# A change to a kernel

A Trainium2 kernel in raw Bass. Each change is traced through the code before it is run; then its result is given, and at the end why.

## The inputs

From the reference program:

~~~python
D_MODEL = 1024
BATCH = 1
SEQ = 256
DEPTH = 2
DEC_BATCH = 8
DEC_SEQ = 8
PAST_LEN = 256
PAGE_SIZE = 128
N_EVEN = (DEPTH + 1) // 2
N_ODD = DEPTH // 2
MOBA_HEADS = 8
MOBA_HEAD_DIM = 64
MOBA_BLOCK = 256
MOBA_TOPK = 3
QUERY_BLOCK = 128
ROPE_THETA = 10000.0
HG_HEADS = 4
HG_DK = 128
HG_DV = 128
HG_CHUNK = 64
LRU_WIDTH = D_MODEL
LRU_HEADS = 4
LRU_BLOCK = LRU_WIDTH // LRU_HEADS
CONV_WIDTH = 4
LRU_C = 8.0
N_GROUPS = 4
EXPERTS_PER_GROUP = 4
N_EXPERTS = N_GROUPS * EXPERTS_PER_GROUP
EXPERT_TOPK = 2
EXPERT_FF = D_MODEL // 2
NORM_EPS = 1e-6
MOBA_WIDTH = MOBA_HEADS * MOBA_HEAD_DIM
HG_KEY_WIDTH = HG_HEADS * HG_DK
HG_VAL_WIDTH = HG_HEADS * HG_DV
EVEN_SPLITS = (MOBA_WIDTH, 2 * MOBA_WIDTH, 3 * MOBA_WIDTH,
               3 * MOBA_WIDTH + HG_KEY_WIDTH,
               3 * MOBA_WIDTH + 2 * HG_KEY_WIDTH,
               3 * MOBA_WIDTH + 2 * HG_KEY_WIDTH + HG_VAL_WIDTH)
EVEN_IN_WIDTH = 3 * MOBA_WIDTH + 2 * HG_KEY_WIDTH + 2 * HG_VAL_WIDTH
~~~

The reference program's inputs, by name, type and shape:

~~~text
x_prompt: float32 [1, 256, 1024]
x_sample: float32 [8, 8, 1024]
c_prompt: float32 [1, 1024]
c_sample: float32 [8, 1024]
cache_k: float32 [1, 20, 128, 8, 64]
cache_v: float32 [1, 20, 128, 8, 64]
state_hgrn: float32 [1, 8, 4, 128, 128]
state_conv: float32 [1, 8, 3, 1024]
state_lru: float32 [1, 8, 1024]
page_table: int32 [8, 2]
ada_w: float32 [2, 1024, 6144]
ada_b: float32 [2, 6144]
norm_mix: float32 [2, 1024]
norm_ffn: float32 [2, 1024]
norm_final: float32 [1024]
w_in_even: float32 [1, 1024, 3584]
w_out_even: float32 [1, 1024, 1024]
hg_lower_bounds: float32 [2, 512]
hg_norm_w: float32 [1, 128]
w_in_odd: float32 [1, 1024, 2048]
conv_w: float32 [1, 4, 1024]
conv_b: float32 [1, 1024]
lru_wa: float32 [1, 4, 256, 256]
lru_ba: float32 [1, 1024]
lru_wx: float32 [1, 4, 256, 256]
lru_bx: float32 [1, 1024]
lru_lambda: float32 [1, 1024]
w_out_odd: float32 [1, 1024, 1024]
router_group_w: float32 [2, 1024, 4]
router_group_b: float32 [2, 4]
router_expert_w: float32 [2, 1024, 16]
router_expert_b: float32 [2, 16]
moe_w1: float32 [2, 16, 1024, 512]
moe_w3: float32 [2, 16, 1024, 512]
moe_w2: float32 [2, 16, 512, 1024]
~~~

## The kernel

This version passes the check below. Parts that the changes do not touch are left out, as marked.

~~~python
from contextlib import ExitStack
import numpy as np
import concourse.bass as bass
from concourse import mybir
P = 128
D = 1024
DT = D // P
NP_TOK, NS_SEQ, S_LEN = 256, 8, 8
NS_TOK = NS_SEQ * S_LEN
T = NP_TOK + NS_TOK
NSEQ = 1 + NS_SEQ
TT = 3
TROWS = (128, 128, 64)
# ... lines 14 to 16 left out
CH = 8
# ... lines 18 to 29 left out
SLOTS = 64
PAIR = 2 * SLOTS
NPAIR = NE // 2
JOBS = NPAIR + 1
NOWHERE = 1000.0
# ... lines 35 to 44 stand in the diff
AT_ODD = AT_MOE[0] + MOE_PIECES
# ... lines 46 to 53 stand in the diff
C_NFIN = C_NFFN + 16
C_LB = C_NFIN + 8
# ... lines 56 to 58 left out
C_BA = C_CONVB + 8
C_BX = C_BA + 8
C_LAM = C_BX + 8
N_COLS = C_LAM + 8
K_ID = 0
# ... lines 64 to 68 left out
K_RANK = K_CM + 4
K_EPS = K_RANK + 4
# ... lines 71 to 77 left out
class Chain:
    def __init__(self, eng, sem):
        self.eng, self.sem, self.n, self.it, self.per = eng, sem, 0, None, 0
    def enter(self, it, per):
        self.it, self.per, self.start = it, per, self.n
    def leave(self, trips):
        assert self.n - self.start == self.per, (self.n - self.start, self.per)
        self.n, self.it = self.start + self.per * trips, None
    def __call__(self, ins):
        ins.then_inc(self.sem, 1)
        self.n += 1
        self.eng.wait_ge(self.sem, self.n if self.it is None else self.it * self.per + self.n)
def build(nc, I, O):
    ctx = ExitStack()
    with ctx:
        sems = {}
        def sem(name):
            if name not in sems:
                sems[name] = ctx.enter_context(nc.semaphore(name))
            return sems[name]
# ... lines 98 to 103 stand in the diff
        hT = sb("hT", P, DT, T)
        uT = sb("uT", P, DT, T)
        tmp = sb("tmp", P, DT, T)
# ... lines 107 to 117 stand in the diff
        most_i = sb("most_i", 1, 2, dt=mybir.dt.int32)
        pages = sb("pages", 1, 2 * NS_SEQ, dt=mybir.dt.int32)
        SCR = 24064
        scr = sb("scr", P, SCR)
        banks = ctx.enter_context(nc.psum_tensor("banks", [P, 8, 512], F32))
        ps = [banks[:, b, :] for b in range(8)]
        sadd = sb("sadd", P, 2, NS_TOK)
        def carve(at, *shape):
            n = int(np.prod(shape))
            assert at + n <= SCR, (at, n)
            v = scr[:, at:at + n]
            if len(shape) == 1:
                return v
            names = "abcd"[:len(shape)]
            return v.rearrange(f"p ({' '.join(names)}) -> p {' '.join(names)}",
                               **{c: s for c, s in zip(names, shape)})
        ident = const[:, K_ID:K_ID + P]
        B = HG * T
        prj = carve(0, 16, T)
# ... lines 137 to 158 left out
        sm = carve(14848, 2, 8)
        assert 14912 <= 12 * B
# ... lines 161 to 167 stand in the diff
        hist = carve(21120, DT, NS_SEQ, 3)
        xc = carve(5336, DT, T)
# ... lines 170 to 178 left out
        lg = carve(0, TT, 20)
# ... lines 180 to 195 left out
        yacc = carve(4864, DT, T)
        utok = carve(7424, TT, D)
# ... lines 198 to 201 left out
        def shift(s):
            l, w = s // 2, s % 2
            return mods[:, l, 24 * w:24 * w + 8, :]
        def gate(s):
            l, w = s // 2, s % 2
            return mods[:, l, 24 * w + 16:24 * w + 24, :]
        block = ctx.enter_context(nc.Block())
        @block.sync
        def _(sp):
# ... lines 211 to 216 left out
            def experts(l):
                at = AT_MOE[l]
# ... lines 219 to 233 left out
        def _(pool):
            pool.dma_start(pages[:, :], I["pages"]).then_inc(sem("pages_in"), 16)
            pool.memset(ones[:, :], 1.0).then_inc(sem("ones_ready"), 1)
            pool.wait_ge(sem("hgrn_done"), 1)
            pool.dma_start(O["hgrn"], S_END).then_inc(sem("hgrn_stored"), 16)
            pool.wait_ge(sem("pages_in"), 16)
            for b in range(NS_SEQ):
# ... lines 241 to 249 left out
                if b == 3:
                    for n, (name, src) in enumerate((("k", ktk), ("v", vtok))):
                        pool.wait_ge(sem("qkv_ev"), 6 + 3 * n)
                        pool.dma_start(O[name][0:256, :].rearrange("(t p) n -> p t n", p=P), src[:, 0:2, :])\
# ... lines 254 to 260 stand in the diff
            pool.dma_start(O["lruT"], ends).then_inc(sem("ends_stored"), 16)
            pool.dma_start(O["convT"], cst).then_inc(sem("ends_stored"), 16)
            pool.wait_ge(sem("hgrn_stored"), 16)
# ... lines 264 to 287 stand in the diff
                    e.activation(dst, src, ACT.Exp).then_inc(sem("rexp_out"), 1)
            def dense(l):
# ... lines 290 to 301 left out
            def routed(l):
# ... lines 303 to 309 left out
                for q in range(JOBS):
# ... lines 311 to 317 left out
                    if q < NPAIR:
                        e.wait_ge(sem(f"ye_ps{l}"), q + 1)
                        e.copy(ye[:, 1, :], ps[6][:, :]).then_inc(sem(f"ye_eva{l}"), 1)
            def experts(l):
# ... lines 322 to 328 stand in the diff
                with e.If(over > 0):
# ... lines 330 to 355 stand in the diff
            e.activation(stat[:, 16:24], ps[7][:, 0:8], ACT.Sqrt, bias=const[:, K_EPS:K_EPS + 1], scale=1.0 / P)\
                .then_inc(sem("orms_ready"), 1)
            e.activation(stat[0:64, 24:28], ps[7][0:64, 8:12], ACT.Sqrt, bias=const[0:64, K_EPS:K_EPS + 1],
                         scale=1.0 / P).then_inc(sem("orms_ready"), 1)
# ... lines 360 to 372 left out
            e.activation(lsp[:, 1, :], lsp[:, 0, :], ACT.Exp, scale=-1.0).then_inc(sem("lam_out"), 1)
            for m in range(16):
                e.wait_ge(sem("lru_ready"), m + 1)
                dst, b = ((rT, C_BA), (iT, C_BX))[m // 8]
                e.activation(dst[:, m % 8, :], ps[4 + m % 4][:, 0:T], ACT.Sigmoid,
                             bias=cols[:, b + m % 8:b + m % 8 + 1]).then_inc(sem("lru_ev"), 1)
# ... lines 379 to 383 left out
            e.activation(t1, rT, ACT.Tanh, scale=-1.0).then_inc(sem("a_ready"), 1)
            e.wait_ge(sem("om_ready"), 1)
            e.activation(t1, t1, ACT.Sqrt).then_inc(sem("root_ready"), 1)
# ... lines 387 to 395 stand in the diff
            def piece(n, rounds=None):
                v = 16 * (n // RING + 1)
                pe.wait_ge(sem(f"piece_in{n % RING}"), v if rounds is None else rounds * 16 + v)
            gone = []
            def used(n):
                gone.append(n % RING)
            def give(ins, name=None):
                if name is not None:
# ... lines 404 to 475 stand in the diff
                if d >= 2:
# ... lines 477 to 518 left out
                last.then_inc(sem("inter_ps"), 1)
# ... lines 520 to 540 stand in the diff
                    last = mm(ps[7][0:rows, 4 * t + h:4 * t + h + 1], tlag[:, h, P * t:P * t + rows], ones[:, 0:1],
# ... lines 542 to 613 left out
            def sample_values(s):
# ... lines 615 to 622 left out
                pe.transpose(ps[2 + s % 2][0:64, 256:384], sc[:, s % 2, 256:320], ident).then_inc(sem("sT_ps"), 1)
# ... lines 624 to 637 left out
            def project_out(at, src, name):
                for i in range(2):
                    project(at + i, src, name, 4 * i)
# ... lines 641 to 655 stand in the diff
                    r3 = None if it is None else it * 3
# ... lines 657 to 685 left out
                    for m in range(DT):
# ... lines 687 to 689 left out
                        last = group(ps[4 + m % 3][:, 0:T],
                                     [(wab2[(at + 4 + f // 2) % RING][:, x, f % 2, P * m:P * m + P], act[:, x, f, :])
                                      for x in range(2) for f in range(FT)])
# ... lines 693 to 698 stand in the diff
                    for p in range(2):
                        pair(p, it)
# ... lines 701 to 707 left out
            def slots(l):
                for n in range(6):
                    t, d0 = n // 2, 4 * (n % 2)
                    rows = TROWS[t]
                    if n >= 4:
                        pe.wait_ge(sem("utok_ev"), 6 * l + n - 3)
                    for d in range(4):
                        last = pe.transpose(ps[n % 4][0:rows, P * d:P * d + P], uT[:, d0 + d, P * t:P * t + rows], ident)
                    last.then_inc(sem("utok_ps"), 1)
# ... lines 717 to 723 left out
            def routed(l):
                at = AT_MOE[l]
                def gather(q, half):
                    w = PAIR if q < NPAIR else SLOTS
                    if half == 0:
                        pe.wait_ge(sem(f"pick_ready{l}"), q + 1)
                        if q == 0:
                            pe.wait_ge(sem("utok_ev"), 6 * l + 6)
# ... lines 732 to 734 left out
                    for d in range(4 * half, 4 * half + 4):
                        for t in range(TT):
                            ins = mm(ps[half][:, PAIR * (d % 4):PAIR * (d % 4) + w], utok[:, t, P * d:P * d + P],
# ... lines 738 to 740 left out
                def hidden(q, i, bank, name):
                    for h in range(2):
# ... lines 743 to 749 left out
                        for kk in range(4 * h, 4 * h + 4):
                            for x in range(2):
                                ins = mm(ps[bank][SLOTS * x:SLOTS * x + SLOTS, :], xe[:, kk, SLOTS * x:SLOTS * x + SLOTS],
# ... lines 753 to 846 left out
            def experts(l):
                slots(l)
                pe.wait_ge(sem("over_ready"), l + 1)
                over = pe.value_load(over_i[0:1, 0:1], min_val=0, max_val=T)
# ... lines 851 to 857 left out
                assert gone == after
            norm(1)
# ... lines 860 to 868 stand in the diff
            for m in range(16):
# ... lines 870 to 883 left out
        def _(v):
            step = Chain(v, sem("v_step"))
            tt, ts, stt, cp = v.tensor_tensor, v.tensor_scalar, v.scalar_tensor_tensor, v.tensor_copy
            MUL, ADD, SUB, MAX, MIN, EQ, GE = ALU.mult, ALU.add, ALU.subtract, ALU.max, ALU.min, ALU.is_equal, ALU.is_ge
            def over(ap, n, axis=2):
                s = list(ap.shape)
                return ap.unsqueeze(axis).broadcast_to(s[:axis] + [n] + s[axis:])
            def bt(x):
                return x.rearrange("p (b t) -> p b t", t=S_LEN)
# ... lines 893 to 916 stand in the diff
                    src = ps[m % 4]
# ... lines 918 to 925 stand in the diff
                step(tt(rt[:, :, eq:eq + 4], rt[:, :, eq:eq + 4], over(const[:, K_RANK:K_RANK + 4], TT, 1), MUL))
                step(v.tensor_reduce(rt[:, :, c:c + 1], rt[:, :, eq:eq + 4], AX, MAX))
                step(tt(rt[:, :, oh:oh + 4], rt[:, :, eq:eq + 4], rt[:, :, c:c + 1].broadcast_to([P, TT, 4]), EQ))
            def router(l):
                if l == 0:
                    v.wait_ge(sem("kv_stored"), 64)
# ... lines 932 to 939 stand in the diff
                    last = tt(rt[:, :, 24 + 4 * g:28 + 4 * g], lg[:, :, 4 + 4 * g:8 + 4 * g],
                              rt[:, :, 20 + g:21 + g].broadcast_to([P, TT, 4]), MUL)
# ... lines 942 to 961 left out
            def slots(l):
                s = slot[:, :, 0:NE]
                v.memset(utok[64:P, 2, :], 0.0).then_inc(sem("utok_zero"), 1)
# ... lines 965 to 988 left out
            def routed(l):
# ... lines 990 to 1009 left out
                def add_out(q):
                    for d in range(DT):
                        v.wait_ge(sem(f"out_ps{l}"), DT * q + d + 1)
                        src = ps[(7, 0, 1)[d % 3]][:, 0:T]
                        ins = cp(yacc[:, d, :], src) if q == 0 else tt(yacc[:, d, :], yacc[:, d, :], src, ADD)
# ... lines 1015 to 1018 left out
                for q in range(JOBS):
# ... lines 1020 to 1036 left out
                    if q < NPAIR:
                        cp(actT, aT_in).then_inc(sem(f"actT_ev{l}"), 1)
# ... lines 1039 to 1044 left out
                    cp(ye[:, 0, :], ps[5][:, :]).then_inc(sem(f"ye_evv{l}"), 1)
# ... lines 1046 to 1048 left out
            def experts(l):
# ... lines 1050 to 1052 left out
                with v.If(full > 0):
                    dense(l)
# ... lines 1055 to 1065 stand in the diff
                    def k(x, per):
                        return x if it is None else it * (2 * per) + x
# ... lines 1068 to 1075 left out
                    for x in range(2):
                        v.wait_ge(sem(f"back_ps{l}"), k(2 * p + x + 1, 2))
                        cp(cb[:, x, :], ps[7][:, 0:T]).then_inc(sem(f"back_ev{l}"), 1)
# ... lines 1079 to 1091 left out
                    for m in range(DT):
                        v.wait_ge(sem(f"out_ps{l}"), k(DT * p + m + 1, DT))
                        tt(yacc[:, m, :], yacc[:, m, :], ps[4 + m % 3][:, 0:T], ADD).then_inc(sem(f"out_ev{l}"), 1)
# ... lines 1095 to 1097 left out
                with v.Fori(1, NPAIR // 2) as it:
                    for p in range(2):
                        pair(p, it)
            v.wait_ge(sem("cols_in"), 16)
# ... lines 1102 to 1127 stand in the diff
            v.wait_ge(sem("lb_ready"), 1)
# ... lines 1129 to 1139 left out
            def lag_out(d):
# ... lines 1141 to 1143 left out
                dst = (oB if d == 0 else tlag).rearrange("p h (c t) -> p h c t", t=CH)[:, :, :, d:CH]
# ... lines 1145 to 1174 left out
            v.wait_ge(sem("s0_in"), 16)
            def turn(t):
                rows = TROWS[t]
                v.wait_ge(sem("turn_ps"), 2 * t + 1)
                cp(ktok[0:rows, t % 2, :], ps[7][0:rows, :]).then_inc(sem("turn_ev"), 1)
# ... lines 1180 to 1205 left out
            def inter(G):
                v.wait_ge(sem("inter_ps"), G + 1)
# ... lines 1208 to 1228 stand in the diff
            for t, rows in enumerate(TROWS):
                for h in range(HG):
# ... lines 1231 to 1235 left out
            tt(mixT[:, 4:8, :], tlag, prj[:, 12:16, :], MUL).then_inc(sem("hgrn_done"), 1)
            v.wait_ge(sem("hgrn_done"), 1)
            v.memset(QX, 0.0)
            for n in range(9):
                t, rows = n % 3, TROWS[n % 3]
                v.wait_ge(sem("qkv_ps"), n + 1)
                src = ps[n % 6][0:rows, :]
                if n >= 6:
                    cp(vtok[0:rows, t, :], src).then_inc(sem("qkv_ev"), 1)
# ... lines 1245 to 1253 left out
                dst = (qtok, ktk)[n // 3][0:rows, t, :]
                tt(dst, rt1[0:rows, :], rt2[0:rows, :], ADD).then_inc(sem("qkv_ev"), 1)
# ... lines 1256 to 1295 left out
            for s in range(4):
# ... lines 1297 to 1309 left out
                cp(pT[0:64, s % 2, 256:384], ps[2 + s % 2][0:64, 256:384]).then_inc(sem("sT_ready"), 1)
# ... lines 1311 to 1328 left out
            tt(L[0], L[2], cols[:, C_LAM:C_LAM + DT], MAX).then_inc(sem("lam_in"), 1)
# ... lines 1330 to 1342 left out
                v.wait_ge(sem("conv_ready"), j + 1)
            for n in range(16):
# ... lines 1345 to 1354 stand in the diff
            v.wait_ge(sem("odd_ev"), 16)
            c = float(np.sqrt(2.0 / np.pi))
            step(tt(t1, gT, gT, MUL))
            step(ts(t1, t1, 0.044715 * c, c, MUL, ADD))
            tt(t1, t1, gT, MUL).then_inc(sem("gelu_in"), 1)
# ... lines 1360 to 1377 left out
            tt(rT, rT, over(L[5], T), MUL).then_inc(sem("loga_ready"), 1)
# ... lines 1379 to 1381 left out
            stt(t1, hs, 1.0, t1, ADD, MUL).then_inc(sem("om_ready"), 1)
# ... lines 1383 to 1400 left out
_OUTS = {"yT": (P, DT, T), "k": (T, 512), "v": (T, 512), "hgrn": (P, NSEQ, HG, P),
         "convT": (P, DT, NSEQ, 3), "lruT": (P, DT, NSEQ)}
def shape_constants():
    f = np.float32
    K = np.zeros((P, N_CONST), f)
    K[:, K_ID:K_ID + P] = np.eye(P, dtype=f)
    half = DH // 2
    inv = np.power(f(10000.0), -np.arange(half, dtype=f) / f(half)).astype(f)
    pos = np.concatenate([np.arange(NP_TOK), np.tile(PAST_PAGES * PAGE + np.arange(S_LEN), NS_SEQ)]).astype(f)
    ang = np.zeros((TT * P, half), f)
    ang[:T] = pos[:, None] * inv[None, :]
    cos, sin = np.cos(ang).astype(f), np.sin(ang).astype(f)
    for t in range(TT):
        r = slice(P * t, P * t + P)
        K[:, K_COS + DH * t:K_COS + DH * t + DH] = np.concatenate([cos[r], cos[r]], 1)
        K[:, K_SIN + DH * t:K_SIN + DH * t + DH] = np.concatenate([-sin[r], sin[r]], 1)
    row, col = np.arange(P)[:, None], np.arange(2 * P)[None, :]
    K[:, K_MP:K_MP + 128] = np.where(col[:, :P] <= row, 0, FAR)
    K[:, K_MP + 128:K_MP + 384] = np.where(col <= row + P, 0, FAR)
    e, q = np.arange(P) // 64, np.arange(P) % 8
    for s in range(4):
        key = np.arange(64)[None, :]
        ok = (key // 8 == (2 * s + e)[:, None]) & (key % 8 <= q[:, None])
        K[:, K_MS + 64 * s:K_MS + 64 * s + 64] = np.where(ok, 0, FAR)
    for c in range(4):
        K[:, K_CM + c] = (np.arange(P) // CH % 4 == c)
    K[:, K_RANK:K_RANK + 4] = [4, 3, 2, 1]
    K[:, K_EPS] = EPS
    K[:, K_TRI:K_TRI + P] = row < np.arange(P)[None, :]
    K[:, K_IOTA:K_IOTA + P] = np.arange(P)
    return K
def kernel(**a):
# ... lines 1433 to 1435 left out
    def feat(x):
        return np.ascontiguousarray(x.reshape(x.shape[0], -1, P).transpose(2, 1, 0))
    def columns(x):
        return x.reshape(-1, P).T
    def pieces(w, n):
        k = w.shape[0] // P
        return w.reshape(k, P, -1, n).transpose(2, 1, 0, 3).reshape(-1, P, k * n)
    even = pieces(a["w_in_even"][0], 512)
    def thirds(l):
        up = [a[n][l].reshape(NE, 2, 4, P, FF).transpose(0, 1, 3, 2, 4).reshape(NE, 2, P, PIECE // 2)
              for n in ("moe_w1", "moe_w3")]
        down = a["moe_w2"][l].reshape(NE, 2, 2, P, D).transpose(0, 1, 3, 2, 4).reshape(NE, 2, P, PIECE // 2)
# ... lines 1448 to 1454 stand in the diff
    cols = np.concatenate([columns(a[n]) for n in ("ada_b", "norm_mix", "norm_ffn", "norm_final", "hg_lower_bounds",
                                                   "hg_norm_w", "conv_w", "conv_b", "lru_ba", "lru_bx", "lru_lambda")], 1)
    rw = np.concatenate([a["router_group_w"], a["router_expert_w"]], 2).reshape(2, DT, P, 20).transpose(2, 0, 1, 3)
    rb = np.concatenate([a["router_group_b"], a["router_expert_b"]], 1)[None]
# ... lines 1459 to 1465 stand in the diff
        "lruT": feat(a["state_lru"][0]),
        "pages": a["page_table"].reshape(1, -1),
# ... lines 1468 to 1470 left out
    I = {k[3:]: nc.dram_tensor(k, x.shape, mybir.dt.from_np(x.dtype), kind="ExternalInput").ap() for k, x in arrays.items()}
    O = {k: nc.dram_tensor(f"out_{k}", s, F32, kind="ExternalOutput").ap() for k, s in _OUTS.items()}
# ... lines 1473 to 1484 left out
~~~

## The check

Each version is built for the chip and then run in the instruction-level simulator with its race detector on. The run must end, and the outputs must be finite and agree with the reference within bounds. A version can fail by a data race, a semaphore race, a deadlock, NaN or inf, wrong values, a read of memory that it has not written, or a refusal by the build. The simulator fills memory that was never written with NaN and refuses most reads of bytes that still belong to an earlier tile. The race detector takes semaphore waits and drains, with what follows from them, as order. Queue order serves between TensorE's matmuls and transposes, except in the row-tile case below; on another engine it does not order a compute instruction's write after an earlier compute instruction's read, whatever the distance. It also counts as data races, when nothing orders them, two engines on one PSUM bank and 32-partition quadrant, reads included; two matmuls from different row tiles of one tiling mode into one bank and quadrant; and two Pool instructions in which different Q7 cores both read or both write the same 16 partitions, the cores being counted from each operand's start partition. A wait on an engine's compute instruction covers its earlier compute instructions. Most reads of SBUF or PSUM bytes last written under another tensor's name are refused, padding included.

## Change 1, to the kernel above

~~~diff
--- before.py
+++ after.py
@@ -35,10 +35,12 @@
 PIECE = 4096
 RING = 4
 ADA_PIECES = 12
+CW = 32
 AT_ADA = 0
-AT_EVEN = ADA_PIECES
-AT_ADA1 = AT_EVEN + 4
-AT_QKV = AT_ADA1 + ADA_PIECES
+AT_EVEN = 4
+AT_BESIDE = AT_EVEN + 4
+BESIDE = 2 * ADA_PIECES - 4
+AT_QKV = AT_BESIDE + BESIDE
 AT_EVEN_OUT = AT_QKV + 3
 MOE_PIECES = 6 * NPAIR + 3
 AT_MOE = (AT_EVEN_OUT + 2, AT_EVEN_OUT + 2 + MOE_PIECES + 7)
@@ -46,8 +48,7 @@
 AT_LRU = AT_ODD + 4
 AT_ODD_OUT = AT_LRU + 1
 N_PIECES = AT_MOE[1] + MOE_PIECES
-assert AT_ODD_OUT + 2 == AT_MOE[1] and ADA_PIECES % RING == 0 and 12 % RING == 0
-ADA_BESIDE = (2, 1, 1, 1, 2, 1, 1, 1, 1, 1)
+assert AT_ODD_OUT + 2 == AT_MOE[1] and 12 % RING == 0
 C_ADAB = 0
 C_NMIX = C_ADAB + 96
 C_NFFN = C_NMIX + 16
@@ -98,6 +99,7 @@
         def sb(name, *shape, dt=F32):
             return ctx.enter_context(nc.sbuf_tensor(name, list(shape), dt))
         ring = [sb(f"ring{s}", P, PIECE) for s in range(RING)]
+        wada = [r[:, :].rearrange("p (k c n) -> p k c n", k=2, c=4) for r in ring]
         w8 = [r[:, :].rearrange("p (k n) -> p k n", k=8) for r in ring]
         wab = [r[:, :].rearrange("p (e k n) -> p e k n", e=2, k=4) for r in ring]
         wab2 = [r[:, :].rearrange("p (e f n) -> p e f n", e=2, f=2) for r in ring]
@@ -107,11 +109,11 @@
         const = sb("const", P, N_CONST)
         cols = sb("cols", P, N_COLS)
         ones = sb("ones", P, P)
-        cT = sb("cT", P, DT, NSEQ)
+        cT = sb("cT", P, DT, CW)
         mods = sb("mods", P, 2, 48, NSEQ)
         gain = sb("gain", P, 4, DT, NSEQ)
         stat = sb("stat", P, 64)
-        diag = sb("diag", P, TT, P)
+        rstd = sb("rstd", P, T)
         rw = sb("rw", P, 2, DT, 20)
         rb = sb("rb", 1, 2, 20)
         over_i = sb("over_i", 1, 1, dt=mybir.dt.int32)
@@ -161,7 +163,10 @@
         rt1 = carve(12 * B + NSEQ * 512, 512)
         rt2 = carve(12 * B + NSEQ * 512 + 512, 512)
         mixT = tmp
-        mrow = tmp[0:NSEQ, 0:4, :].rearrange("p m t -> p (m t)")[:, 0:1024].rearrange("p (b n) -> p b n", b=2)
+        mrows = [x.rearrange("p m t -> p (m t)")[:, 0:512] for x in (uT[:, 0:2, :], tmp[:, 0:2, :])]
+        sq = carve(16000, DT, T)
+        rms = carve(18560, T)
+        rcol = stat[:, 48:51]
         gT = carve(0, DT, T)
         recP = carve(2560, DT, NP_TOK + 3)
         recS = carve(4632, DT, NS_SEQ, S_LEN + 3)
@@ -254,7 +259,7 @@
                             .then_inc(sem("kv_stored"), 16)
                         pool.dma_start(O[name][256:T, :], src[0:64, 2, :]).then_inc(sem("kv_stored"), 16)
             pool.wait_ge(sem("kv_stored"), 64)
-            pool.wait_ge(sem("h_ready"), 2)
+            pool.wait_ge(sem("h_ready"), 2 * DT)
             pool.dma_start(hist, I["convT"]).then_inc(sem("hist_in"), 16)
             pool.dma_start(lru0, I["lruT"]).then_inc(sem("hist_in"), 16)
             pool.wait_ge(sem("ends_ready"), 1)
@@ -264,24 +269,28 @@
             pool.wait_ge(sem("ends_stored"), 32)
         @block.scalar
         def _(e):
-            for name, dst in (("cT", cT[:, :, :]), ("cols", cols[:, :]), ("const", const[:, :]), ("xT", hT[:, :, :]),
+            for name, dst in (("cT", cT[:, :, :]), ("xT", hT[:, :, :]), ("const", const[:, :]), ("cols", cols[:, :]),
                               ("rw", rw[:, :, :, :]), ("rb", rb[:, :, :])):
                 e.dma_start(dst, I[name]).then_inc(sem(f"{name}_in"), 16)
             e.dma_start(S_END[:, 1:NSEQ, :, :], I["s0"]).then_inc(sem("s0_in"), 16)
             def norm(n):
+                for m in range(DT):
+                    if n == 0 and m == 0:
+                        e.wait_ge(sem("xT_in"), 16)
+                    elif n >= 1:
+                        e.wait_ge(sem("h_ready"), DT * (n - 1) + m + 1)
+                    e.activation(sq[:, m, :], hT[:, m, :], ACT.Square).then_inc(sem("sq_ready"), 1)
                 if n == 0:
-                    e.wait_ge(sem("xT_in"), 16)
                     e.wait_ge(sem("const_in"), 16)
-                else:
-                    e.wait_ge(sem("h_ready"), n)
-                for c in range(2):
-                    e.activation(tmp[:, 4 * c:4 * c + 4, :], hT[:, 4 * c:4 * c + 4, :], ACT.Square)\
-                        .then_inc(sem("sq_ready"), 1)
                 e.wait_ge(sem("sumsq_ready"), n + 1)
-                e.activation(stat[:, 0:2], ps[7][:, 0:2], ACT.Sqrt, bias=const[:, K_EPS:K_EPS + 1], scale=1.0 / D)\
+                e.activation(rms, ps[7][:, 0:T], ACT.Sqrt, bias=const[:, K_EPS:K_EPS + 1], scale=1.0 / D)\
                     .then_inc(sem("rms_ready"), 1)
-                e.activation(stat[0:64, 2:3], ps[7][0:64, 2:3], ACT.Sqrt, bias=const[0:64, K_EPS:K_EPS + 1],
-                             scale=1.0 / D).then_inc(sem("rms_ready"), 1)
+            def shift_prompt():
+                e.wait_ge(sem("gain_ready"), 1)
+                e.wait_ge(sem("h_scaled"), 1)
+                for m in range(1, DT, 2):
+                    e.activation(uT[:, m, 0:NP_TOK], tmp[:, m, 0:NP_TOK], ACT.Identity, scale=gain[:, 0, m, 0:1],
+                                 bias=shift(0)[:, m, 0:1]).then_inc(sem("u_odd"), 1)
             def router(l):
                 for n, (dst, src) in enumerate(((rt[:, :, 4:8], rt[:, :, 0:4]), (rt[:, :, 41:42], rt[:, :, 40:41]))):
                     e.wait_ge(sem("rexp_in"), 2 * l + n + 1)
@@ -322,7 +331,10 @@
                 for n in range(6):
                     t, d0 = n // 2, 512 * (n % 2)
                     e.wait_ge(sem("utok_ps"), 6 * l + n + 1)
-                    e.copy(utok[0:TROWS[t], t, d0:d0 + 512], ps[n % 4][0:TROWS[t], :]).then_inc(sem("utok_ev"), 1)
+                    if n == 0:
+                        e.wait_ge(sem("rcol_ready"), l + 1)
+                    e.activation(utok[0:TROWS[t], t, d0:d0 + 512], ps[n % 4][0:TROWS[t], :], ACT.Copy,
+                                 scale=rcol[0:TROWS[t], t:t + 1]).then_inc(sem("utok_ev"), 1)
                 router(l)
                 e.wait_ge(sem("over_ready"), l + 1)
                 over = e.value_load(over_i[0:1, 0:1], min_val=0, max_val=T)
@@ -330,26 +342,21 @@
                     dense(l)
                 with e.Else():
                     routed(l)
-            def ada_row(j, trips=None):
-                k = 0 if trips is None else trips * RING
-                e.wait_ge(sem("ada_ps"), k + j + 1)
-                if trips is not None or j >= 2:
-                    e.wait_ge(sem("ada_turned"), k + j - 1)
-                e.copy(mrow[:, j % 2, :], ps[j % 2 if j < ADA_PIECES else 4][0:NSEQ, :]).then_inc(sem("ada_row"), 1)
-            for j in range(RING):
-                ada_row(j)
-            with e.Fori(1, ADA_PIECES // RING) as it:
-                for j in range(RING):
-                    ada_row(j, it)
-            e.wait_ge(sem("ada_turned"), ADA_PIECES)
+            def ada_row(g):
+                e.wait_ge(sem("ada_ps"), g + 1)
+                if g >= 2:
+                    e.wait_ge(sem("ada_turned"), g)
+                e.copy(mrows[min(g, 1)], ps[4][:, :]).then_inc(sem("ada_row"), 1)
             norm(0)
+            ada_row(0)
+            shift_prompt()
             e.wait_ge(sem("lb_in"), 1)
             e.activation(stat[:, 8:12], stat[:, 12:16], ACT.Sigmoid).then_inc(sem("lb_ready"), 1)
             for dst, src in ((xlag, 0), (tlag, 1), (wlag[0], 3)):
                 e.wait_ge(sem("prj_ev"), 4 * (src + 1))
                 e.activation(dst, prj[:, 4 * src:4 * src + 4, :], ACT.Sigmoid).then_inc(sem("hsig_ready"), 1)
-            for j in range(ADA_PIECES, 2 * ADA_PIECES):
-                ada_row(j)
+            for g in range(1, 6):
+                ada_row(g)
             e.wait_ge(sem("inter_ev"), NCHUNK // 4)
             e.activation(tlag, oB, ACT.Square).then_inc(sem("osq_ready"), 1)
             e.wait_ge(sem("osum_ready"), 1)
@@ -387,9 +394,10 @@
             norm(3)
             experts(1)
             norm(4)
-            e.wait_ge(sem("y_ready"), 1)
-            e.dma_start(O["yT"], uT[:, :, :]).then_inc(sem("y_stored"), 16)
-            e.wait_ge(sem("y_stored"), 16)
+            for c in range(4):
+                e.wait_ge(sem("y_ready"), c + 1)
+                e.dma_start(O["yT"][:, 2 * c:2 * c + 2, :], uT[:, 2 * c:2 * c + 2, :]).then_inc(sem("y_stored"), 16)
+            e.wait_ge(sem("y_stored"), 64)
         @block.tensor
         def _(pe):
             mm = pe.matmul
@@ -404,72 +412,62 @@
                     ins.then_inc(sem(name), 1)
                 elif gone:
                     ins.then_inc(sem(f"piece_used{gone.pop(0)}"), 1)
-            def group(out, pairs, first=True, final=True):
+            def group(out, pairs, first=True, final=True, u_of=None):
                 for i, (a, b) in enumerate(pairs):
+                    if u_of is not None:
+                        u_chunk(u_of, i)
                     last = mm(out, a, b, start=(first and i == 0), stop=(final and i == len(pairs) - 1))
                     if gone and i < len(pairs) - 1:
                         last.then_inc(sem(f"piece_used{gone.pop(0)}"), 1)
                 return last
             def norm(n):
-                for c in range(2):
-                    pe.wait_ge(sem("sq_ready"), 2 * n + c + 1)
-                for t, rows in enumerate(TROWS):
-                    last = group(ps[7][0:rows, t:t + 1],
-                                 [(tmp[:, k, P * t:P * t + rows], ones[:, 0:1]) for k in range(DT)])
-                last.then_inc(sem("sumsq_ready"), 1)
-                pe.wait_ge(sem("rdiag_ready"), n + 1)
-                for t, rows in enumerate(TROWS):
-                    last = mm(ps[6][:, P * t:P * t + rows], ones[0:rows, :], diag[0:rows, t, 0:rows],
-                              start=True, stop=True)
-                last.then_inc(sem("rstd_ready"), 1)
-            def project(at, src, name, n0=0, src_tiles=DT):
+                for m in range(DT):
+                    pe.wait_ge(sem("sq_ready"), DT * n + m + 1)
+                    ins = mm(ps[7][:, 0:T], ones[:, :], sq[:, m, :], start=(m == 0), stop=(m == DT - 1))
+                    give(ins, "sumsq_ready" if m == DT - 1 else None)
+            def u_chunk(n, k):
+                if n == 0 and k % 2:
+                    pe.wait_ge(sem("u_odd"), k // 2 + 1)
+                else:
+                    pe.wait_ge(sem("u_ready"), (0, 4, 12, 20)[n] + (k // 2 if n == 0 else k) + 1)
+            def project(at, src, name, n0=0, u_of=None):
                 piece(at)
                 for m in range(4):
                     n = n0 + m
                     if n >= 4:
                         pe.wait_ge(sem(f"{name}_ev"), n - 3)
                     last = group(ps[n % 4][:, 0:T],
-                                 [(w8[at % RING][:, k, P * m:P * m + P], src[:, k, :]) for k in range(DT)])
+                                 [(w8[at % RING][:, k, P * m:P * m + P], src[:, k, :]) for k in range(DT)],
+                                 u_of=u_of if n == 0 else None)
                     last.then_inc(sem(f"{name}_ps"), 1)
                 used(at)
+            def ada_product(g, j):
+                n = AT_ADA + j if g == 0 else AT_BESIDE + 4 * (g - 1) + j
+                piece(n)
+                if j == 0 and g >= 1:
+                    pe.wait_ge(sem("ada_row"), g)
+                for k in range(2):
+                    for c in range(4):
+                        ins = mm(ps[4][CW * c:CW * c + CW, :], cT[:, 2 * j + k, :], wada[n % RING][:, k, c, :],
+                                 start=(j == 0 and k == 0), stop=(j == 3 and k == 1))
+                        give(ins, "ada_ps" if j == 3 and k == 1 and c == 3 else None)
+                used(n)
+            def ada_turn(g):
+                pe.wait_ge(sem("ada_row"), g + 1)
+                if g >= 1:
+                    pe.wait_ge(sem("ada_ev"), g)
+                for m in range(4):
+                    last = pe.transpose(ps[5][:, P * m:P * m + P], mrows[min(g, 1)][:, P * m:P * m + P], ident)
+                last.then_inc(sem("ada_turned"), 1)
+            pe.wait_ge(sem("ones_ready"), 1)
+            norm(0)
             pe.wait_ge(sem("cT_in"), 16)
-            def ada_product(j, at, trips=None):
-                k = 0 if trips is None else trips * RING
-                bank = ps[j % 2 if j < ADA_PIECES else 4]
-                piece(at, trips)
-                if j >= ADA_PIECES:
-                    pe.wait_ge(sem("ada_row"), j)
-                elif trips is not None or j >= 2:
-                    pe.wait_ge(sem("ada_row"), k + j - 1)
-                group(bank[0:NSEQ, :], [(cT[:, kk, :], w8[at % RING][:, kk, :]) for kk in range(DT)])\
-                    .then_inc(sem("ada_ps"), 1)
-                used(at)
-            def ada_turn(j, trips=None):
-                k = 0 if trips is None else trips * RING
-                pe.wait_ge(sem("ada_row"), k + j + 1)
-                if trips is not None or j >= 1:
-                    pe.wait_ge(sem("ada_ev"), k + j)
-                bank = ps[2 if j < ADA_PIECES else 5]
-                for m in range(4):
-                    last = mm(bank[:, NSEQ * m:NSEQ * m + NSEQ], mrow[:, j % 2, P * m:P * m + P],
-                              ident[0:NSEQ, 0:NSEQ], start=True, stop=True)
-                last.then_inc(sem("ada_turned"), 1)
+            for j in range(4):
+                ada_product(0, j)
             pe.wait_ge(sem("const_in"), 16)
-            for j in range(RING):
-                ada_product(j, j)
-                if j >= 1:
-                    ada_turn(j - 1)
-            with pe.Fori(1, ADA_PIECES // RING) as it:
-                for j in range(RING):
-                    ada_product(j, j, it)
-                    ada_turn(j - 1, it)
-            ada_turn(ADA_PIECES - 1)
-            pe.wait_ge(sem("ones_ready"), 1)
-            pe.wait_ge(sem("const_in"), 16)
-            norm(0)
-            pe.wait_ge(sem("u_ready"), 1)
+            ada_turn(0)
             for i in range(4):
-                project(AT_EVEN + i, uT, "prj", 4 * i)
+                project(AT_EVEN + i, uT, "prj", 4 * i, u_of=0)
             for d in range(CH):
                 X = (xlag, xlag2)[d % 2]
                 pe.wait_ge(sem("xlag_ready"), d + 1)
@@ -520,21 +518,19 @@
             pe.wait_ge(sem("lag_ev"), CH)
             turn(0)
             updates(0)
-            beside = ADA_PIECES
             for G in range(NCHUNK // 4):
                 if G % 4 == 1 and G // 4 + 1 < TT:
                     turn(G // 4 + 1)
                 if G < 8:
                     updates(G + 1)
-                for _ in range(ADA_BESIDE[G]):
-                    ada_product(beside, AT_ADA1 + beside - ADA_PIECES)
-                    if beside > ADA_PIECES:
-                        ada_turn(beside - 1)
-                    beside += 1
+                if G % 2 == 0 and G >= 2:
+                    ada_turn(G // 2)
+                for j in range(2):
+                    ada_product(G // 2 + 1, 2 * (G % 2) + j)
                 outputs(G)
                 if G == 8:
                     updates(9)
-            ada_turn(beside - 1)
+            ada_turn(5)
             pe.wait_ge(sem("osq_ready"), 1)
             for t, rows in enumerate(TROWS):
                 for h in range(HG):
@@ -641,15 +637,20 @@
             pe.wait_ge(sem("spv_ev"), 4)
             project_out(AT_EVEN_OUT, mixT, "res0")
             def router(l):
-                pe.wait_ge(sem("u_ready"), 2 * l + 2)
+                u_chunk(2 * l + 1, DT - 1)
                 if l == 0:
                     pe.wait_ge(sem("rw_in"), 16)
                     pe.wait_ge(sem("rb_in"), 16)
                 for t, rows in enumerate(TROWS):
                     last = group(ps[5][0:rows, 20 * t:20 * t + 20],
                                  [(uT[:, k, P * t:P * t + rows], rw[:, l, k, :]) for k in range(DT)]
-                                 + [(ones[0:1, 0:rows], rb[0:1, l, :])])
+                                 + [(rms[0:1, P * t:P * t + rows], rb[0:1, l, :])])
                 last.then_inc(sem("logits_ps"), 1)
+                pe.wait_ge(sem("rstd_ready"), 2 * l + 2)
+                for t, rows in enumerate(TROWS):
+                    last = mm(ps[5][0:rows, 64 + t:65 + t], rstd[0:1, P * t:P * t + rows], ones[0:1, 0:1],
+                              start=True, stop=True)
+                last.then_inc(sem("rcol_ps"), 1)
             def dense(l):
                 def pair(p, it=None):
                     at = AT_MOE[l] + 6 * p
@@ -693,6 +694,7 @@
                         last.then_inc(sem(f"out_ps{l}"), 1)
                     used(at + 4)
                     used(at + 5)
+                pe.wait_ge(sem(f"zeroed{l}"), 1)
                 for p in range(2):
                     pair(p)
                 with pe.Fori(1, NPAIR // 2) as it:
@@ -860,9 +862,8 @@
             router(0)
             experts(0)
             norm(2)
-            pe.wait_ge(sem("u_ready"), 3)
             for i in range(4):
-                project(AT_ODD + i, uT, "odd", 4 * i)
+                project(AT_ODD + i, uT, "odd", 4 * i, u_of=2)
             pe.wait_ge(sem("conv_ready"), CONV)
             piece(AT_LRU)
             wl = ring[AT_LRU % RING][:, :].rearrange("p (g h k n) -> p g h k n", g=2, h=4, k=2)
@@ -893,24 +894,41 @@
             def bt3(x):
                 return x.rearrange("p m (b t) -> p m b t", t=S_LEN)
             def norm(n):
-                v.wait_ge(sem("rms_ready"), 2 * n + 2)
-                step(v.reciprocal(stat[:, 4:6], stat[:, 0:2]))
-                step(v.reciprocal(stat[0:64, 6:7], stat[0:64, 2:3]))
-                for t, rows in enumerate(TROWS):
-                    last = ts(diag[0:rows, t, :], ident[0:rows, :], stat[0:rows, 4 + t:5 + t], None, MUL)
-                last.then_inc(sem("rdiag_ready"), 1)
-                v.wait_ge(sem("rstd_ready"), n + 1)
-                step(tt(tmp[:, :, :], hT[:, :, :], over(ps[6][:, 0:T], DT, 1), MUL))
+                v.wait_ge(sem("rms_ready"), n + 1)
+                if n in (0, 4):
+                    v.reciprocal(rstd[:, :], rms).then_inc(sem("rstd_ready"), 1)
+                    v.wait_ge(sem("rstd_ready"), n + 1)
+                if n == 0:
+                    tt(tmp[:, :, :], hT[:, :, :], over(rstd[:, :], DT, 1), MUL).then_inc(sem("h_scaled"), 1)
+                    v.wait_ge(sem("h_scaled"), 1)
+                elif n == 4:
+                    for c in range(4):
+                        x = uT[:, 2 * c:2 * c + 2, :]
+                        tt(x, x, over(rstd[:, :], 2, 1), MUL).then_inc(sem("y_ready"), 1)
+                else:
+                    step(tt(bt3(tmp[:, :, NP_TOK:T]), over(shift(n)[:, :, 1:NSEQ], S_LEN, 3),
+                            over(bt(rms[:, NP_TOK:T]), DT, 1), MUL))
+                    tt(uT[:, :, NP_TOK:T], uT[:, :, NP_TOK:T], tmp[:, :, NP_TOK:T], ADD)
+                    for m in range(DT):
+                        stt(uT[:, m, 0:NP_TOK], rms[:, 0:NP_TOK], shift(n)[:, m, 0:1], uT[:, m, 0:NP_TOK], MUL, ADD)\
+                            .then_inc(sem("u_ready"), 1)
+                    v.reciprocal(rstd[:, :], rms).then_inc(sem("rstd_ready"), 1)
+                    v.wait_ge(sem("rstd_ready"), n + 1)
+            def shift_first():
+                us, ts_ = bt3(uT[:, :, NP_TOK:T]), bt3(tmp[:, :, NP_TOK:T])
+                step(tt(us, ts_, over(gain[:, 0, :, 1:NSEQ], S_LEN, 3), MUL))
+                tt(us, us, over(shift(0)[:, :, 1:NSEQ], S_LEN, 3), ADD)
+                for m in range(0, DT, 2):
+                    ts(uT[:, m, 0:NP_TOK], tmp[:, m, 0:NP_TOK], gain[:, 0, m, 0:1], shift(0)[:, m, 0:1], MUL, ADD)\
+                        .then_inc(sem("u_ready"), 1)
+            def gained(n, m):
+                v.wait_ge(sem("h_ready"), DT * (n - 1) + m + 1)
                 if n == 4:
-                    for m in range(DT):
-                        last = ts(uT[:, m, :], tmp[:, m, :], cols[:, C_NFIN + m:C_NFIN + m + 1], None, MUL)
-                    last.then_inc(sem("y_ready"), 1)
-                    return
-                for m in range(DT):
-                    ts(uT[:, m, 0:NP_TOK], tmp[:, m, 0:NP_TOK], gain[:, n, m, 0:1], shift(n)[:, m, 0:1], MUL, ADD)
-                step(tt(bt3(uT[:, :, NP_TOK:T]), bt3(tmp[:, :, NP_TOK:T]), over(gain[:, n, :, 1:NSEQ], S_LEN, 3), MUL))
-                tt(bt3(uT[:, :, NP_TOK:T]), bt3(uT[:, :, NP_TOK:T]), over(shift(n)[:, :, 1:NSEQ], S_LEN, 3), ADD)\
-                    .then_inc(sem("u_ready"), 1)
+                    ts(uT[:, m, :], hT[:, m, :], cols[:, C_NFIN + m:C_NFIN + m + 1], None, MUL)
+                else:
+                    ts(uT[:, m, 0:NP_TOK], hT[:, m, 0:NP_TOK], gain[:, n, m, 0:1], None, MUL)
+            def gained_sample(n):
+                tt(bt3(uT[:, :, NP_TOK:T]), bt3(hT[:, :, NP_TOK:T]), over(gain[:, n, :, 1:NSEQ], S_LEN, 3), MUL)
             def residual(n, name):
                 for m in range(DT):
                     v.wait_ge(sem(f"{name}_ps"), m + 1)
@@ -918,8 +936,10 @@
                     step(tt(bt(sadd[:, m % 2, :]), bt(src[:, NP_TOK:T]), over(gate(n)[:, m, 1:NSEQ], S_LEN), MUL))
                     stt(hT[:, m, 0:NP_TOK], src[:, 0:NP_TOK], gate(n)[:, m, 0:1], hT[:, m, 0:NP_TOK], MUL, ADD)\
                         .then_inc(sem(f"{name}_ev"), 1)
-                    last = tt(hT[:, m, NP_TOK:T], hT[:, m, NP_TOK:T], sadd[:, m % 2, :], ADD)
-                last.then_inc(sem("h_ready"), 1)
+                    v.wait_ge(sem(f"{name}_ev"), m + 1)
+                    tt(hT[:, m, NP_TOK:T], hT[:, m, NP_TOK:T], sadd[:, m % 2, :], ADD).then_inc(sem("h_ready"), 1)
+                    gained(n + 1, m)
+                gained_sample(n + 1)
             def top1(src, m, eq, c, oh):
                 step(v.tensor_reduce(rt[:, :, m:m + 1], src, AX, MAX))
                 step(tt(rt[:, :, eq:eq + 4], src, rt[:, :, m:m + 1].broadcast_to([P, TT, 4]), GE))
@@ -932,8 +952,13 @@
                 step(v.memset(lg, 0.0))
                 v.memset(comb[:, :, NE:NE + 4], 0.0)
                 v.wait_ge(sem("logits_ps"), l + 1)
-                cp(lg[:, 0:2, :], ps[5][:, 0:40].rearrange("p (t n) -> p t n", t=2))
-                step(cp(lg[0:64, 2, :], ps[5][0:64, 40:60]))
+                v.wait_ge(sem("rcol_ps"), l + 1)
+                cp(rcol[:, 0:2], ps[5][:, 64:66])
+                cp(rcol[0:64, 2:3], ps[5][0:64, 66:67]).then_inc(sem("rcol_ready"), 1)
+                v.wait_ge(sem("rcol_ready"), l + 1)
+                for t, rows in enumerate(TROWS):
+                    last = ts(lg[0:rows, t, :], ps[5][0:rows, 20 * t:20 * t + 20], rcol[0:rows, t:t + 1], None, MUL)
+                step(last)
                 top1(lg[:, :, 0:4], 8, 12, 16, 20)
                 tt(rt[:, :, 0:4], lg[:, :, 0:4], rt[:, :, 8:9].broadcast_to([P, TT, 4]), SUB).then_inc(sem("rexp_in"), 1)
                 for g in range(GROUPS):
@@ -1055,11 +1080,17 @@
                 with v.Else():
                     routed(l)
                 n = 2 * l + 1
+                step(tt(bt3(yacc[:, :, NP_TOK:T]), bt3(yacc[:, :, NP_TOK:T]), over(gate(n)[:, :, 1:NSEQ], S_LEN, 3), MUL))
+                step(tt(hT[:, :, NP_TOK:T], hT[:, :, NP_TOK:T], yacc[:, :, NP_TOK:T], ADD))
                 for m in range(DT):
-                    stt(hT[:, m, 0:NP_TOK], yacc[:, m, 0:NP_TOK], gate(n)[:, m, 0:1], hT[:, m, 0:NP_TOK], MUL, ADD)
-                step(tt(bt3(yacc[:, :, NP_TOK:T]), bt3(yacc[:, :, NP_TOK:T]), over(gate(n)[:, :, 1:NSEQ], S_LEN, 3), MUL))
-                tt(hT[:, :, NP_TOK:T], hT[:, :, NP_TOK:T], yacc[:, :, NP_TOK:T], ADD).then_inc(sem("h_ready"), 1)
+                    stt(hT[:, m, 0:NP_TOK], yacc[:, m, 0:NP_TOK], gate(n)[:, m, 0:1], hT[:, m, 0:NP_TOK], MUL, ADD)\
+                        .then_inc(sem("h_ready"), 1)
+                    gained(n + 1, m)
+                if n + 1 < 4:
+                    gained_sample(n + 1)
             def dense(l):
+                v.wait_ge(sem("utok_ps"), 6 * l + 6)
+                tt(uT[:, :, :], uT[:, :, :], over(rstd[:, :], DT, 1), MUL)
                 v.memset(yacc, 0.0).then_inc(sem(f"zeroed{l}"), 1)
                 v.wait_ge(sem(f"zeroed{l}"), 1)
                 def pair(p, it=None):
@@ -1102,26 +1133,22 @@
             v.wait_ge(sem("const_in"), 16)
             tt(stat[:, 12:16], cols[:, C_LB:C_LB + 4], cols[:, C_LB + 4:C_LB + 8], SUB).then_inc(sem("lb_in"), 1)
             flat_mods = mods[:, :, :, :].rearrange("p l m b -> p (l m) b")
-            def ada(j, trips=None):
-                at = 4 * j if trips is None else trips * (4 * RING) + 4 * j
-                v.wait_ge(sem("ada_turned"), j + 1 if trips is None else trips * RING + (j + 1))
-                tt(flat_mods[:, bass.ds(at, 4), :],
-                   ps[2 if j < ADA_PIECES else 5][:, 0:4 * NSEQ].rearrange("p (m b) -> p m b", b=NSEQ),
-                   over(cols[:, bass.ds(at + C_ADAB, 4)], NSEQ), ADD).then_inc(sem("ada_ev"), 1)
-            def gains(l):
-                v.wait_ge(sem("ada_ev"), ADA_PIECES * (l + 1))
-                for w in range(2):
-                    c = (C_NMIX, C_NFFN)[w] + 8 * l
-                    last = stt(gain[:, 2 * l + w, :, :], mods[:, l, 24 * w + 8:24 * w + 16, :], 1.0,
-                               over(cols[:, c:c + 8], NSEQ), ADD, MUL)
-                step(last)
-            for j in range(RING):
-                ada(j)
-            with v.Fori(1, ADA_PIECES // RING) as it:
-                for j in range(RING):
-                    ada(j, it)
-            gains(0)
+            def ada(g):
+                v.wait_ge(sem("ada_turned"), g + 1)
+                b = cols[:, C_ADAB + 16 * g:C_ADAB + 16 * g + 16].rearrange("p (c m) -> p c m", c=4)
+                tt(flat_mods[:, 16 * g:16 * g + 16, :].rearrange("p (c m) b -> p c m b", c=4),
+                   ps[5][:, :].rearrange("p (m c b) -> p c m b", m=4, c=4)[:, :, :, 0:NSEQ],
+                   over(b, NSEQ, 3), ADD).then_inc(sem("ada_ev"), 1)
+            def gains(l, w):
+                c = (C_NMIX, C_NFFN)[w] + 8 * l
+                v.wait_ge(sem("ada_ev"), 3 * l + 1 + 2 * w)
+                stt(gain[:, 2 * l + w, :, :], mods[:, l, 24 * w + 8:24 * w + 16, :], 1.0,
+                    over(cols[:, c:c + 8], NSEQ), ADD, MUL).then_inc(sem("gain_ready"), 1)
             norm(0)
+            ada(0)
+            gains(0, 0)
+            v.wait_ge(sem("gain_ready"), 1)
+            shift_first()
             for n in range(16):
                 v.wait_ge(sem("prj_ps"), n + 1)
                 cp(prj[:, n, :], ps[n % 4][:, 0:T]).then_inc(sem("prj_ev"), 1)
@@ -1208,21 +1235,21 @@
                 tt(oB[:, :, 32 * G:32 * G + 32], oB[:, :, 32 * G:32 * G + 32],
                    ps[6][:, 0:128].rearrange("p (h n) -> p h n", h=HG), ADD).then_inc(sem("inter_ev"), 1)
             turn(0)
-            beside = ADA_PIECES
             for G in range(NCHUNK // 4):
                 if G < 8:
                     chain(G)
                 if G % 4 == 1 and G // 4 + 1 < TT:
                     turn(G // 4 + 1)
-                for _ in range(ADA_BESIDE[G]):
-                    if beside > ADA_PIECES:
-                        ada(beside - 1)
-                    beside += 1
+                if G % 2 == 0 and G >= 2:
+                    ada(G // 2)
                 inter(G)
                 if G >= 8:
                     chain(G)
-            ada(beside - 1)
-            gains(1)
+            ada(5)
+            gains(0, 1)
+            gains(1, 0)
+            gains(1, 1)
+            v.wait_ge(sem("gain_ready"), 4)
             v.wait_ge(sem("orms_ready"), 2)
             step(v.reciprocal(stat[:, 32:40], stat[:, 16:24]))
             step(v.reciprocal(stat[0:64, 40:44], stat[0:64, 24:28]))
@@ -1345,10 +1372,10 @@
                 v.wait_ge(sem("odd_ps"), n + 1)
                 src, m = ps[n % 4], n % 8
                 if n < 8:
-                    cp(recP[:, m, 3:3 + NP_TOK], src[:, 0:NP_TOK])
-                    cp(recS[:, m, :, 3:3 + S_LEN], bt(src[:, NP_TOK:T])).then_inc(sem("odd_ev"), 1)
+                    tt(recP[:, m, 3:3 + NP_TOK], src[:, 0:NP_TOK], rstd[:, 0:NP_TOK], MUL)
+                    tt(recS[:, m, :, 3:3 + S_LEN], bt(src[:, NP_TOK:T]), bt(rstd[:, NP_TOK:T]), MUL).then_inc(sem("odd_ev"), 1)
                 else:
-                    cp(gT[:, m, :], src[:, 0:T]).then_inc(sem("odd_ev"), 1)
+                    tt(gT[:, m, :], src[:, 0:T], rstd[:, :], MUL).then_inc(sem("odd_ev"), 1)
                     if n < 8 + CONV:
                         v.wait_ge(sem("odd_ev"), 8)
                         conv(n - 8)
@@ -1448,7 +1475,10 @@
         return np.concatenate([*up, down], 1)
     lru = np.stack([a["lru_wa"][0], a["lru_wx"][0]]).reshape(2, 4, 2, P, 256).transpose(3, 0, 1, 2, 4).reshape(1, P, PIECE)
     odd = pieces(a["w_in_odd"][0], 512)
-    w = np.concatenate([pieces(a["ada_w"][0], 512), even[3:7], pieces(a["ada_w"][1], 512), even[0:3],
+    def quarters(w):
+        return w.reshape(4, 2, P, 3, 4, 512).transpose(3, 0, 2, 1, 4, 5).reshape(-1, P, PIECE)
+    ada = np.concatenate([quarters(a["ada_w"][0]), quarters(a["ada_w"][1])])
+    w = np.concatenate([ada[0:4], even[3:7], ada[4:], even[0:3],
                         pieces(a["w_out_even"][0], 512), odd[2:4], odd[0:2], lru, pieces(a["w_out_odd"][0], 512)])
     x = np.concatenate([a["x_prompt"].reshape(-1, D), a["x_sample"].reshape(-1, D)])
     c = np.concatenate([a["c_prompt"], a["c_sample"]])
@@ -1459,7 +1489,7 @@
     n_phys = a["cache_k"].shape[1]
     kT = a["cache_k"][0].reshape(n_phys, PAGE, PAIRS, P).transpose(0, 3, 2, 1).reshape(n_phys, P, 512)
     arrays = {
-        "w": w, "ew": np.stack([thirds(0), thirds(1)]), "xT": feat(x), "cT": feat(c), "cols": cols, "const": shape_constants(), "rw": rw, "rb": rb,
+        "w": w, "ew": np.stack([thirds(0), thirds(1)]), "xT": feat(x), "cT": np.concatenate([feat(c), np.zeros((P, DT, CW - NSEQ), np.float32)], 2), "cols": cols, "const": shape_constants(), "rw": rw, "rb": rb,
         "kT": kT, "v": a["cache_v"][0].reshape(n_phys, PAGE, 512),
         "s0": a["state_hgrn"][0].transpose(2, 0, 1, 3),
         "convT": a["state_conv"][0].reshape(NS_SEQ, 3, DT, P).transpose(3, 2, 0, 1),
~~~

### Trace

1. Hunks in order.
 - Constants: `CW = 32`, `AT_EVEN = 4`, `AT_BESIDE = 8`, `BESIDE = 20`, so `AT_QKV = 28`; `ADA_BESIDE` goes.
 - Buffers: `wada` ring view, `cT` 8x32, `diag` gives way to `rstd` [128, 320].
 - Scratch: `mrow` gives way to `mrows` in `uT`/`tmp`; new `sq = carve(16000, DT, T)`, `rms = carve(18560, T)`, `rcol` in `stat`.
 - Pool: wait on `h_ready` 16.
 - Scalar: load order, `norm` per chunk, `shift_prompt`, scaled `utok`, `ada_row` per group, output in four pieces.
 - Tensor: `norm` into bank 7, `u_chunk`, column-tiled `ada_product` into bank 4, `ada_turn` into bank 5, `router` with `rms` and `rcol`, a `zeroed` wait.
 - Vector: `norm`, `shift_first`, `gained`, `residual`, router scaling, `ada`, `gains`, the odd projection times `rstd`.
 - Host: `quarters`, padded `cT`.

2. Ring counts. Old `AT_QKV` = 12 + 4 + 12 = 28; new 8 + 20 = 28. The host order `ada[0:4], even[3:7], ada[4:]` gives 4, 4 and 20 pieces. Group 1 starts at piece 8 and group 5 ends at 8 + 16 + 3 = 27. The sequence closes.

3. `ada_product` legality. `cT[:, 2 * j + k, :]` is 128x32, `wada` 128x512, output `ps[4][CW * c:CW * c + CW, :]` at partitions 0, 32, 64, 96. These are column tiles of full row depth, one quadrant each, one bank, 512 fp32. Does `start` on chunk c=1 clear c=0? The Trainium skill's PSUM page gives the zero region as bank times the quadrants written, so each quadrant keeps its own group. Legal. All 32 columns of `cT` are loaded, zeros included, so all 128 rows of bank 4 are defined.

4. `norm(0)` on the tensor engine: `ones` stationary, `sq[:, m, :]` moving, N = 320, bank 7, one group over m = 0..7. `sumsq_ready` rises at m = 7, and the result is on all partitions, so `rms` and `rstd` need no diagonal product. Values are sound.

5. What lies under `sq` and `rms`? `B = HG * T` = 4 * 320 = 1280, so 12 * B = 15360. `sq` takes 16000..18560 and `rms` 18560..18880 of `scr`. The kept lines say `rt1 = carve(12 * B + NSEQ * 512, 512)`, that is 19968, leaving 9 * 512 = 4608 words from 15360 to an earlier occupant.

6. Which occupant? `S_END` has a [128, 9, 4, 128] shape (it is stored whole to `O["hgrn"]`, whose shape is `(P, NSEQ, HG, P)`): 4608 words, exactly `NSEQ * 512`. Its defining line is among those left out. The `sb` allocations are all printed and none is `S_END`; `uT` or `tmp` has only 2560 words, so it should be a carve of `scr`. The kept `assert 14912 <= 12 * B` keeps the scratch up to `sm` below that start. `rt1`/`rt2` just above it fit work done while Pool's store of `S_END` may still run. Finally 19968 + 8 * 512 = 24064 = `SCR`. All this places `S_END` at 15360..19968, as an inference.

7. Who writes there first? Scalar issues `e.dma_start(S_END[:, 1:NSEQ, :, :], I["s0"]).then_inc(sem("s0_in"), 16)`. This covers 15360 + 512 = 15872 to 19968. Next comes `norm(0)`: `e.wait_ge(sem("xT_in"), 16)`, then `e.activation(sq[:, m, :], hT[:, m, :], ACT.Square)` into 16000 + 320m. Is `s0_in` awaited before? The printed wait is Vector's `v.wait_ge(sem("s0_in"), 16)`, long after `norm(0)`. `xT_in` belongs to another DMA, and the Trainium skill's DMA page says the completion semaphore is the ordering available, with issue through one queue no substitute. So for m = 0 (16000..16320), m = 4 (17280..17600), m = 7 (18240..18560) and then `rms` (18560..18880), an ACT write meets the DMA's write to the same bytes, and nothing orders them. The old code squared into `tmp`, clear of `S_END`.

8. Does it recur? At `norm(1)` the same squares land on `S_END`, while Pool's `O["hgrn"]` store is awaited only by `pool.wait_ge(sem("hgrn_stored"), 16)` at the tail as printed. That may be a second race; lines left out could add a wait.

9. `mrows[0]` in `uT`: ACT writes it after `ada_ps` 1, the transposes read it, and `ada(0)` waits for `ada_turned` 1 before `shift_first` writes `uT`. `shift_prompt` waits for `gain_ready`, which follows `ada(0)`. Ordered.

10. The `ada` layout. The host `quarters` gives column 2048g + 512c + n, so feature tile 16g + 4c + m with m = n // 128. After `ada_turn`, `ps[5]` column 128m + 32c + b holds tile 16g + 4c + m. The reader is `rearrange("p (m c b) -> p m c b", m=4, c=4)`, an m-then-c walk, while the output is `"p (c m) b -> p c m b"`, c-then-m. Both are 4x4x9, so shapes agree. Output position (0, 1) is tile 16g + 1 but receives m = 0, c = 1, which is tile 16g + 4; position (1, 1) is right. Twelve of every sixteen tiles are permuted. `shift`, `gain` and `gate` then carry wrong features: finite but wrong outputs, independent of any left-out line.

11. The delayed normalisation. For n = 1..3 `gained` stores h * gain and `norm` adds rms * shift, so dividing later by rms is exact. The odd projection multiplies by `rstd`, `dense` scales `uT`, and `utok` takes `rcol`. The router bias uses `rms[0:1, ...]`, then the logits take `rcol`; that cancels to the bias.

12. Counts. `h_ready` rises 8 per residual and 8 per `experts`; `norm(n)` waits 8(n - 1) + m + 1. Pool's 16 is reached after `experts(0)`. `u_ready`: 4 at norm 0, then 8 each, matching bases 0, 4, 12, 20. `gain_ready` reaches 4, and group indices 1, 3, 4, 6 of `ada_ev` match `gains`. `y_ready` gives 4 and `y_stored` 64. No deadlock appears here.

13. `dense` overwriting `uT`: it waits for `utok_ps` 6l + 6, which follows the router's reads on the same queue of matmuls, and `zeroed` holds the experts until the scaling is done. Closed.

14. Ranking. The earliest fault is the unordered overlap of the `s0` load and `sq`/`rms` at `norm(0)`, present on every schedule since no printed semaphore separates them; it rests on the inferred place of `S_END`. The permuted modulation of step 10 is certain from printed lines but shows only when outputs are compared. The forecast is a data race reported first, with wrong values as the alternative should `S_END` lie elsewhere.

Verdict before the run: it fails with a data race (chance of passing: 3 in 100).

### Result

The version failed with a data race.

~~~text
RaceCondition: Single-core race (core 0)
WRITE(scr) without proper synchronization with prior op WRITE(scr) that updates s0_in to 16, but this WRITE only waited on s0_in >= 0. The prior op is SDMA packets on HWDGE queue of Activation (qActDynamicHW) engines 0,1,2,3,4,5,6,7,8,9,10,11,12,13,14,15 (#6 on engine 0).
Prior Instruction I-653 : ACT DMACopy out=[dt.float32@scr_set+15872:[[24064, 128], [1, 4096]]] in=[dt.float32@in_s0_set:[[4096, 128], [1, 4096]]] queue=qActDynamicHW mode=Copy oob_is_err=True cce_op=AluOpType.bypass single_packet=False ant_dge_precooked=True  update:S[s0_in]+=16
Current Instruction I-655 : ACT Activation wait:S[xT_in]>=16 out=[dt.float32@scr_set+16000:[[24064, 128], [1, 320]]] in=[dt.float32@hT_set:[[2560, 128], [1, 320]], 0, 1, 0] func=ActivationFunctionType.Square  update:S[sq_ready]++1
~~~

## Trying a fix

Step 7 found it: I-653 is the `s0` load at `scr` 15872, I-655 the first `Square` at 16000, which waits only for `xT_in`. While `sq` and `rms` lie there, the load has to follow their last use in `norm(0)`. Step 8's possible overlap gets its own wait.

~~~diff
--- before.py
+++ after.py
@@ -273,5 +273,4 @@
                               ("rw", rw[:, :, :, :]), ("rb", rb[:, :, :])):
                 e.dma_start(dst, I[name]).then_inc(sem(f"{name}_in"), 16)
-            e.dma_start(S_END[:, 1:NSEQ, :, :], I["s0"]).then_inc(sem("s0_in"), 16)
             def norm(n):
                 for m in range(DT):
@@ -279,4 +278,6 @@
                         e.wait_ge(sem("xT_in"), 16)
                     elif n >= 1:
+                        if n == 1 and m == 0:
+                            e.wait_ge(sem("hgrn_stored"), 16)
                         e.wait_ge(sem("h_ready"), DT * (n - 1) + m + 1)
                     e.activation(sq[:, m, :], hT[:, m, :], ACT.Square).then_inc(sem("sq_ready"), 1)
@@ -351,4 +352,5 @@
             ada_row(0)
             shift_prompt()
+            e.dma_start(S_END[:, 1:NSEQ, :, :], I["s0"]).then_inc(sem("s0_in"), 16)
             e.wait_ge(sem("lb_in"), 1)
             e.activation(stat[:, 8:12], stat[:, 12:16], ACT.Sigmoid).then_inc(sem("lb_ready"), 1)
~~~

`sumsq_ready` ends the reads of `sq`, and `h_scaled`, awaited in `shift_prompt`, follows the `reciprocal` that reads `rms`. The moved load therefore meets no earlier access. The `hgrn_stored` wait guards the squares of `norm(1)`. No count changes, and nothing before the load needs `s0_in`. The main risk is left-out scratch that `sq` or `rms` may overlap at a later norm. Chance of passing: 77 in 100.

The patched version passed the check.

The run confirms that moving the load behind `shift_prompt()` cures the reported race; the patched version was not run on a chip. It gives up the load's overlap with `norm(0)`. The wait on `hgrn_stored` rests on left-out lines, which may order that store already. No run tested it alone, so it is unproven and may add more order than needed.

## Why change 1 failed

The deciding rule is in the Trainium skill's DMA page: a DMA's data is known to have landed once its full completion count has been waited for, by the engine that touches those bytes next or by one that it waits on. An earlier place on the issuing queue does not serve.

Before the change, `norm(0)` squared into `tmp` and kept its roots in `stat`, so neither met the loaded state. A wait on `s0_in` before the squares would have ended the race but let them destroy that state, so while `sq` and `rms` lie there the load has to come after their last use in `norm(0)`.

A chip could compute wrong values: squares that land after the load spoil the initial state, and a load that lands on squares not yet read spoils the sums. Not run.

The trace in hindsight. Steps 5 to 7 decided it. Step 6 rested on an inference, as the `S_END` carve is left out; the message's offset 15872 = 15360 + 512 bears it out.

Step 10's "finite but wrong outputs, independent of any left-out line" is false: the patched version keeps those `ada` lines and its outputs agree. Step 14's "certain from printed lines" repeats the error. Step 10 quotes the reader rightly but misreads its order: it is `rearrange("p (m c b) -> p c m b", m=4, c=4)`, a c-then-m walk like that of the output. Position (c, m) therefore receives tile 16g + 4c + m, and no tile is permuted.

Step 8's possible second race stays open: the patched version adds a wait there, so its pass does not show whether left-out lines already order the store.

To carry over. When a change moves a temporary into a shared scratch tensor, check its writes against the DMAs issued earlier on those words, loads and stores alike. Look for a wait that covers that DMA's full completion count, and check whether loaded data must outlive the temporary.
